# A change to a kernel

A Trainium2 kernel in raw Bass. Each change is traced through the code before it is run; then its result is given, and at the end why.

## The inputs

From the reference program:

~~~python
D_MODEL = 1024
BATCH = 1
SEQ = 2048
DEPTH = 1
DEC_BATCH = 8
DEC_SEQ = 8
PAST_LEN = 1024
PAGE_SIZE = 128
D_MIX = D_MODEL
H_M = 5
HD_M = 128
D_M = H_M * HD_M
H_A = 6
HD_A = 64
D_A = H_A * HD_A
CONV_W = 4
MLSTM_CHUNK = 64
DILATED_PATTERNS = ((128, 1), (512, 4), (2048, 16))
MAX_WINDOW = 2048
D_FF = ((8 * D_MODEL + 767) // 768) * 256
N_IN = 4 * D_M + 2 * H_M + 3 * D_A
EPS = 1e-6
kernel_name = "hymba_mlstm_dilated_swa_decoder_step"
_drawn_inputs = setup_inputs
def setup_inputs(seed: int = 0) -> dict:
    key = jax.random.key(seed)
    ks = jax.random.split(key, 24)
    f32 = jnp.float32
    wb = min(MAX_WINDOW, PAST_LEN)
    def nrm(k, shape, s=1.0):
        return s * jax.random.normal(k, shape, f32)
    return {
        "x_prompt": nrm(ks[0], (BATCH, SEQ, D_MODEL)),
        "x_sample": nrm(ks[1], (DEC_BATCH, DEC_SEQ, D_MODEL)),
        "cache_kv": nrm(ks[2], (DEPTH, DEC_BATCH, wb, 2, H_A, HD_A)),
        "state_C": nrm(ks[3], (DEPTH, DEC_BATCH, H_M, HD_M, HD_M), 0.05),
        "state_n": nrm(ks[4], (DEPTH, DEC_BATCH, H_M, HD_M), 0.1),
        "state_m": nrm(ks[5], (DEPTH, DEC_BATCH, H_M), 0.5),
        "state_conv": nrm(ks[6], (DEPTH, DEC_BATCH, CONV_W - 1, 2 * D_M)),
        "g_mix_pre": 1.0 + nrm(ks[7], (DEPTH, D_MODEL), 0.02),
        "g_mix_post": 1.0 + nrm(ks[8], (DEPTH, D_MODEL), 0.02),
        "g_ffn_pre": 1.0 + nrm(ks[9], (DEPTH, D_MODEL), 0.02),
        "g_ffn_post": 1.0 + nrm(ks[10], (DEPTH, D_MODEL), 0.02),
        "w_in": nrm(ks[11], (DEPTH, D_MODEL, N_IN), D_MODEL ** -0.5),
        "b_gates": jnp.concatenate(
            [nrm(ks[12], (DEPTH, H_M), 0.1),
             jnp.linspace(3.0, 6.0, H_M, dtype=f32)[None] + nrm(ks[13], (DEPTH, H_M), 0.1)], axis=-1),
        "w_conv": nrm(ks[14], (DEPTH, CONV_W, 2 * D_M), CONV_W ** -0.5),
        "g_mh": 1.0 + nrm(ks[15], (DEPTH, D_M), 0.02),
        "w_out": nrm(ks[16], (DEPTH, D_MIX, D_MODEL), D_MIX ** -0.5),
        "w_gate": nrm(ks[17], (DEPTH, D_MODEL, D_FF), D_MODEL ** -0.5),
        "w_up": nrm(ks[18], (DEPTH, D_MODEL, D_FF), D_MODEL ** -0.5),
        "w_down": nrm(ks[19], (DEPTH, D_FF, D_MODEL), D_FF ** -0.5),
    }
def setup_inputs(seed=0):
    import zlib
    import numpy as np
    out = dict(_drawn_inputs(seed))
    spreads = {}
    factors = {'g_mix_post': 3.604, 'g_ffn_pre': 3.429, 'g_ffn_post': 5.047, 'g_mh': 3.737}
    for name, (base, spread) in spreads.items():
        noise = np.random.default_rng([zlib.crc32(name.encode()), seed]).standard_normal(out[name].shape)
        drawn = base * np.exp(spread * noise) if base else spread * noise
        out[name] = __import__('jax').numpy.asarray(drawn.astype(out[name].dtype))
    for name, factor in factors.items():
        out[name] = (out[name] * factor).astype(out[name].dtype)
    return out
~~~

## The kernel

This version passes the check below. Parts that the changes do not touch are left out, as marked.

~~~python
from contextlib import ExitStack
import concourse.bass as bass
from concourse import mybir
F32 = mybir.dt.float32
BF16 = mybir.dt.bfloat16
ALU = mybir.AluOpType
ACT = mybir.ActivationFunctionType
ds = bass.ds
P = 128
D_MODEL = 1024
SEQ = 2048
DEC_BATCH = 8
DEC_SEQ = 8
PAST_LEN = 1024
H_M, HD_M = 5, 128
H_A, HD_A = 6, 64
D_M = H_M * HD_M
D_A = H_A * HD_A
CONV_W = 4
HIST = CONV_W - 1
D_FF = ((8 * D_MODEL + 767) // 768) * 256
EPS = 1e-6
NSAMP = DEC_BATCH * DEC_SEQ
# ... lines 24 to 27 left out
CHUNK = 512
# ... lines 29 to 34 left out
PAIRS = H_A // 2
# ... lines 36 to 38 left out
SEGMENTS = TILES + DEC_BATCH
FAR = PAST_LEN - 512
FAR_STRIDE = 16
FAR_TILES = FAR * DEC_SEQ // FAR_STRIDE // P
NEAR_TILES = (PAST_LEN - FAR) // P
# ... lines 44 to 49 stand in the diff
        (self.x_prompt, self.x_sample, self.cache_kv, self.state_C, self.state_n, self.state_m, self.state_conv,
         self.g_mix_pre, self.g_mix_post, self.g_ffn_pre, self.g_ffn_post, self.w_in, self.b_gates, self.w_conv, self.g_mh,
# ... lines 52 to 57 left out
class Sems:
    def __init__(self, nc):
        self._nc, self._taken = nc, []
    def new(self, *names):
# ... lines 62 to 73 left out
    for slot in range(2):
        body(slot, slot, P, 0, slot == 0)
    with engine.Fori(1, TILES // 2) as pair:
        for slot in range(2):
            body(pair * 2 + slot, slot, P, pair, False)
    body(SAMPLE_TILE, 0, NSAMP, TILES // 2, False)
def product(pe, out, w_hi, w_lo, x_hi, x_lo, first, last, in_parts=False):
    pe.matmul(out, w_hi, x_hi, start=first, stop=False, skip_group_check=in_parts)
    pe.matmul(out, w_hi, x_lo, start=False, stop=False, skip_group_check=in_parts)
    return pe.matmul(out, w_lo, x_hi, start=False, stop=last, skip_group_check=in_parts)
DILATIONS = (1, 4, 16)
BAND = (2 * P, 2 * P, P)
# ... lines 86 to 88 left out
VROW = 2 * 2 * (HD_A + 1)
def pattern_units():
    units = []
    for pair in range(PAIRS):
# ... lines 93 to 102 left out
CLASSES = DILATIONS[2]
# ... lines 104 to 115 left out
def cached_rows(queue, g, tile, loaded, b, first):
    cols = slice(first, first + D_A)
# ... lines 118 to 122 left out
def stage_inputs_and_prompt_attention(nc, g, sems):
# ... lines 124 to 135 left out
    PT, PROBS, STAGES, AHEAD, LOWS, SORTS = 3, 3, 3, 3, 8, 8
    SOFT_AT = (13, 14, 15)
    SOFT_PARTS = (slice(0, 12 * P), slice(12 * P, NTOK))
    stores_before = lambda slot, step: (step - slot + STAGES - 1) // STAGES
    with ExitStack() as ctx:
        sb = lambda n, s, d=F32, to=ctx: to.enter_context(nc.sbuf_tensor(n, s, d))
        pb = lambda n, w=CHUNK, to=ctx: to.enter_context(nc.psum_tensor(n, [P, w], F32))
        keys = g.a_keys[:, :].bitcast(BF16).rearrange("p (i q a n) -> p i q a n", i=2, q=PAIRS, a=2)
        k_hi, k_lo = keys[:, 0, :, :, :], keys[:, 1, :, :, :]
# ... lines 145 to 171 left out
        probs = [sb(f"a_probs{i}", [P, CHUNK]) for i in range(PROBS)]
        pt_hi = [sb(f"a_pt_hi{i}", [P, CHUNK], BF16) for i in range(PT)]
        pt_lo = [sb(f"a_pt_lo{i}", [P, CHUNK], BF16) for i in range(PT)]
        bias = [g.m_w_raw0[:, i * 4:(i + 1) * 4, :].rearrange("p (h a) c -> p h (a c)", h=2) for i in range(2)]
        stage = [sb(f"a_stage{i}", [P, 4, 2, ROW]) for i in range(STAGES)]
        low = sb("a_low", [P, LOWS, 4])
        ps_s = [pb(f"a_ps_s{i}") for i in range(2)]
        ps_t = [pb(f"a_ps_t{i}") for i in range(2)]
        ps_o = [pb(f"a_ps_o{i}") for i in range(2)]
# ... lines 181 to 219 left out
        with nc.Block() as block:
# ... lines 221 to 389 left out
                def scores(u):
                    pair, pat, a, q_tiles = units[u]
                    if u % per_pair == 0:
                        pe.wait_ge(q_done, (pair + 1) * n_q if pair else 1)
                    if u == AHEAD:
                        pe.wait_ge(q_done, n_q)
                    if pat == 2 and units[u - 1][1] != 2:
                        pe.wait_ge(q_sorted, (pair + 1) * SORTS)
                    if u >= 2:
                        pe.wait_ge(s_done, u - 1)
                    at = 0
                    for r, b in q_tiles:
                        n = len(key_blocks(pat, r, b))
                        q = (q_cls[:, a, r * P:(r + 1) * P] if pat == 2 else
                             query_tile(q_st[pair % 2][:, a, 0:SEQ], pat, r, b))
                        for k, first in ((k_hi, True), (k_lo, False)):
                            mm = nc.tensor.matmul(ps_s[u % 2][:, at:at + n * P], q, key_run(k[:, pair, a, :], pat, r, b + 1 - n, n),
                                                  start=first, stop=not first)
                        at += n * P
                    mm.then_inc(s_ready, 1)
# ... lines 410 to 419 left out
                def weigh_values(u):
                    pair, pat, a, q_tiles = units[u]
                    k = sequence_of(u)
                    if u == 0 or sequence_of(u - 1) != k:
                        pe.wait_ge(v_in[k % 2], value_loads(k) * 16)
                        if k and k % 3 == 0:
                            pe.wait_ge(v_more, k // 3 * CLASSES // 2 * 16)
                    pe.wait_ge(p_done, u + 1)
                    if u >= 2:
                        pe.wait_ge(o_kept, u - 1)
                    at = 0
                    for j, (r, b) in enumerate(q_tiles):
                        out = ps_o[u % 2][:, j * (HD_A + 1):(j + 1) * (HD_A + 1)]
                        blocks = key_blocks(pat, r, b)
                        for i, (kr, kb) in enumerate(blocks):
                            tile = v[k % 2][:, kb * DILATIONS[pat] + kr, :].rearrange("p (i a c) -> p i a c", i=2, a=2)
                            here = slice(at, at + P)
                            mm = product(nc.tensor, out, pt_hi[u % PT][:, here], pt_lo[u % PT][:, here], tile[:, 0, a, :],
                                         tile[:, 1, a, :], i == 0, i == len(blocks) - 1)
                            at += P
                    mm.then_inc(pv_done, 1)
# ... lines 441 to 477 left out
            def _(act):
# ... lines 479 to 557 left out
                def soften(part, step):
                    cols = SOFT_PARTS[part]
# ... lines 560 to 619 left out
            def _(dve):
# ... lines 621 to 629 left out
                def keep_lower(t):
                    cols = slice(t * P, t * P + rows_of(t))
# ... lines 632 to 644 left out
                def keep_rows(t):
# ... lines 646 to 662 left out
                    nc.vector.tensor_copy(kv[s][:, 0:D_A].rearrange("p (h d) -> p h d", h=H_A), once).then_inc(kv_done, 1)
# ... lines 664 to 667 left out
                    nc.vector.tensor_copy(vb[s][:, :, 0, :, 0:HD_A], rows).then_inc(vh_done, 1)
                    dve.wait_ge(vh_done, t + 1)
                    nc.vector.tensor_tensor(vb[s][:, :, 1, :, 0:HD_A], rows, vb[s][:, :, 0, :, 0:HD_A], ALU.subtract).then_inc(v_done, 1)
                def keep_keys(t):
                    if t == TILES:
                        dve.wait_ge(k_turned, t + 1)
                        nc.vector.tensor_copy(g.k_new[:, :], ps_kt[:, 0:PAIRS * NSAMP]).then_inc(k_done, 1)
                        return
                    dve.wait_ge(k_high, t + 1)
                    nc.vector.tensor_tensor(key_tile(k_lo, t), turned_keys, key_tile(k_hi, t), ALU.subtract).then_inc(k_done, 1)
                def keep_queries(pair, i):
                    nth, (c0, n) = pair * n_q + i, CHUNKS[i]
                    dve.wait_ge(q_hi_done, nth + 1)
                    st = q_st[pair % 2]
                    for a in range(2):
                        src = ps_q[nth % 2][a * HD_A:(a + 1) * HD_A, 0:n]
# ... lines 684 to 691 stand in the diff
                    last.then_inc(q_done, 1)
                def mask_scores(u):
# ... lines 694 to 701 left out
                    dve.wait_ge(s_ready, u + 1)
                    at = 0
                    for j, (r, b) in enumerate(q_tiles):
                        n = len(key_blocks(pat, r, b)) * P
                        off = BAND[pat] - n
                        last = nc.vector.tensor_tensor_reduce(
# ... lines 708 to 710 left out
                    last.then_inc(s_done, 1)
# ... lines 712 to 764 left out
TAB_LOG, TAB_SIZE = 0, 4
# ... lines 766 to 773 left out
def stage_sample_and_gates(nc, g, sems):
    NEW = CACHE_TILES * P
    BIG = CHUNK // P
    with ExitStack() as ctx:
        sb = lambda n, s, d=F32: ctx.enter_context(nc.sbuf_tensor(n, s, d))
        pb = lambda n, s: ctx.enter_context(nc.psum_tensor(n, s, F32))
        two = lambda n, s, d=F32: [sb(f"{n}{i}", s, d) for i in range(2)]
        k_raw = [g.s_k_raw0, sb("s_k_raw1", [P, CACHE_TILES, D_A])]
# ... lines 782 to 793 stand in the diff
        lf, soft, b_sum = row("g_lf"), row("g_soft"), row("g_b_sum")
# ... lines 795 to 804 left out
        own = sb("g_own", [H_M, H_M, SEGMENTS])
# ... lines 806 to 808 left out
        ps_big = [pb(f"s_ps_big{i}", [P, CHUNK]) for i in range(2)]
# ... lines 810 to 819 stand in the diff
            "g_tab_in", "g_carries_in", "g_zeroed", "g_gates_turned", "g_tables_done", "g_f_copied", "g_lf_done",
            "g_m_done", "g_b_done", "g_ends_done", "g_decay_log", "g_decay_exp", "g_rows_exp", "g_log_u_done", "g_u_done",
            "g_log_w_done", "g_log_e_done", "g_own_done", "g_decay_ready", "g_tok_ready", "g_tok_done", "g_out_dma")
# ... lines 823 to 832 stand in the diff
        with nc.Block() as block:
            @block.sync
            def _(sp):
                def keys(b):
                    cached_rows(sp, g, k_raw[b % 2], k_in[b % 2], b, 0)
                def values(b):
                    cached_rows(sp, g, v[b % 2], v_in[b % 2], b, D_A)
                    sp.dma_start(v[b % 2][0:DEC_SEQ, CACHE_TILES, :], g.kv_sample[ds(b * DEC_SEQ, DEC_SEQ), D_A:])\
                        .then_inc(v_in[b % 2], 16)
                keys(1)
                conv_src = g.w_conv.rearrange("i (c p) -> i c p", p=P)
                for i in range(CONV_W):
                    sp.dma_start(conv_rows[i * 2 * H_M:(i + 1) * 2 * H_M, :], conv_src[i, :, :]).then_inc(tab_in, 16)
                sp.dma_start(gain_rows, g.g_mh).then_inc(tab_in, 16)
                sp.dma_start(hist_rows, g.state_conv).then_inc(tab_in, 16)
                sp.dma_start(n_rows, g.state_n).then_inc(tab_in, 16)
                values(0)
                with nc.allow_non_contiguous_dma(reason="a transposed state of 40 numbers"):
                    sp.dma_start(m_state[:, :], g.state_m.rearrange("b h -> h b")).then_inc(carries_in, 16)
                sp.dma_start(b_sum[:, :], g.carries).then_inc(carries_in, 16)
                sp.dma_start(own[:, :, :], g.own_head).then_inc(carries_in, 16)
                sp.wait_ge(k_turned, PAIRS)
                keys(2)
                values(1)
                sp.wait_ge(k_turned, 2 * PAIRS)
                keys(3)
                for b in range(2, DEC_BATCH):
                    if b + 2 < DEC_BATCH:
                        sp.wait_ge(k_turned, (b + 1) * PAIRS)
                        keys(b + 2)
                    sp.wait_ge(o_ready, b - 1)
# ... lines 864 to 874 left out
            def _(pool):
# ... lines 876 to 879 left out
            def _(pe):
# ... lines 881 to 883 left out
                def turn_tables():
                    pe.wait_ge(tab_in, 7 * 16)
                    n = CONV_W * 2 * H_M
                    nc.tensor.transpose(ps_o[:, 0:n], conv_rows, g.ident[0:n, 0:n])
                    nc.tensor.transpose(ps_o[:, 64:64 + H_M], gain_rows, g.ident[0:H_M, 0:H_M])
                    n = DEC_BATCH * H_M
                    nc.tensor.transpose(ps_o[:, 128:128 + n], n_rows, g.ident[0:n, 0:n])
                    n = DEC_BATCH * HIST
                    for c in range(2 * H_M):
                        mm = nc.tensor.transpose(ps_o[:, 256 + c * n:256 + (c + 1) * n], hist_rows[:, c * P:(c + 1) * P],
                                                 g.ident[0:n, 0:n])
                    mm.then_inc(gates_turned, 1)
# ... lines 896 to 909 left out
                def turn_k(b, slot, nth, pair):
                    if pair == 0:
                        hold(k_in[slot], (nth + 1) * (FAR_TILES + 1) * 16)
                    i, bank = b * PAIRS + pair, (slot * PAIRS + pair) % 2
                    hold(big_done, max(i - 1, 0))
                    hold(small_done, max(i - 1, 0))
                    for tile in range(CACHE_TILES):
                        to = ps_big[bank] if tile < BIG else ps_small[bank]
                        at = tile % BIG * P
                        mm = nc.tensor.transpose(to[:, at:at + P], k_raw[slot][:, tile, pair * P:(pair + 1) * P],
# ... lines 920 to 944 stand in the diff
                    hold(o_kept, b)
# ... lines 946 to 953 stand in the diff
                    if more == 2:
                        turn_k(b + 2, slot, nth + 1, 0)
                    if b == DEC_BATCH - 1:
                        for i in range(EARLY_GROUPS, len(groups)):
# ... lines 958 to 974 stand in the diff
                            turn_tokens(i)
                for pair in range(PAIRS):
                    turn_k(0, 0, 0, pair)
                for pair in range(PAIRS - 1):
                    turn_k(1, 1, 0, pair)
                scores(0, 0)
                turn_k(1, 1, 0, PAIRS - 1)
                turn_tables()
                batches(attend)
# ... lines 984 to 991 stand in the diff
                        nc.scalar.activation(k_hi[slot][:, pair, CHUNK:NEW], ps_small[bank][:, 0:NEW - CHUNK],
                                             ACT.Copy).then_inc(small_hi, 1)
                def exponential(b, slot):
                    act.wait_ge(s_done, b * 2 + 2)
                    nc.scalar.activation(probs[slot][:, :], probs[slot][:, :], ACT.Exp, bias=low[slot][:, 1:2], scale=-1.0,
                                         accum_out=den[slot][:, :]).then_inc(exp_done, 1)
                def token_row(at, src):
# ... lines 999 to 1017 stand in the diff
                        act.wait_ge(m_done, 1 + DEC_BATCH)
# ... lines 1019 to 1021 left out
                        token_row(ROW_W, log_w[:, :])
# ... lines 1023 to 1044 stand in the diff
                                                ALU.subtract).then_inc(big_done, 1)
# ... lines 1046 to 1068 stand in the diff
                    dve.wait_ge(exp_done, b + 1)
                    nc.vector.reciprocal(rden[slot][:, :], den[slot][:, :]).then_inc(rden_done, 1)
                    dve.wait_ge(rden_done, b + 1)
                    nc.vector.tensor_scalar(probs[slot][:, :], probs[slot][:, :], rden[slot][:, 0:1], None,
                                            ALU.mult).then_inc(p_done, 1)
                def keep_tables():
                    dve.wait_ge(gates_turned, 1)
                    taps = ps_o[:, 0:CONV_W * 2 * H_M].rearrange("p (i j h) -> p h j i", i=CONV_W, j=2)
                    conv = tab[:, :, TAB_CONV:TAB_CONV + 2 * CONV_W].rearrange("p h (j i) -> p h j i", j=2)
                    nc.vector.tensor_scalar(conv[:, :, 0, :], taps[:, :, 0, :], 0.5, None, ALU.mult)
                    nc.vector.tensor_scalar(conv[:, :, 1, :], taps[:, :, 1, :], 0.5 * K_SCALE, None, ALU.mult)
                    nc.vector.tensor_scalar(tab[:, :, TAB_GAIN], ps_o[:, 64:64 + H_M], 0.5, None, ALU.mult)
                    nc.vector.tensor_copy(tab[:, :, TAB_N:], ps_o[:, 128:128 + DEC_BATCH * H_M].rearrange("p (b h) -> p h b", h=H_M))
                    hist = ps_o[:, 256:256 + 2 * H_M * DEC_BATCH * HIST].rearrange("p (j h r) -> p j h r", j=2, h=H_M)
                    for j in range(2):
                        at = TAB_HIST + j * DEC_BATCH * HIST
                        last = nc.vector.tensor_copy(tab[:, :, at:at + DEC_BATCH * HIST], hist[:, j, :, :])
                    last.then_inc(tables_done, 1)
                def log_forget():
                    dve.wait_ge(g.soft_done, 7)
                    dve.wait_ge(f_copied, 1)
                    nc.vector.scalar_tensor_tensor(lf[:, :], fgate[:, :], 0.0, soft[:, :], ALU.min, ALU.subtract).then_inc(lf_done, 1)
# ... lines 1091 to 1096 left out
                def sample_maxima():
                    for s in range(DEC_BATCH):
                        here = slice(SEQ + s * DEC_SEQ, SEQ + (s + 1) * DEC_SEQ)
# ... lines 1100 to 1117 left out
                def log_inputs():
                    dve.wait_ge(zeroed, 3)
                    nc.vector.tensor_tensor(stack[0:H_M, :], gates[0:H_M, :], b_sum[:, :], ALU.subtract).then_inc(log_u_done, 1)
                    nc.vector.tensor_tensor(u[:, :], b_sum[:, :], m, ALU.subtract).then_inc(u_done, 1)
# ... lines 1122 to 1131 left out
                def keep_decays():
                    dve.wait_ge(decay_ready, 1)
                    nc.vector.tensor_copy(tab[:, :, TAB_DECAY:TAB_DECAY + SEGMENTS],
                                          ps_small[0][:, 0:H_M * SEGMENTS].rearrange("p (h s) -> p h s", h=H_M))
                def keep_tokens(i):
                    group = groups[i]
                    n = P if group[0] < TILES else NSAMP
                    dve.wait_ge(tok_ready, i + 1)
                    src = TOK_BANKS[i][0:n, 0:len(group) * P].rearrange("p (t q r) -> p r t q", t=len(group), q=TAB_SIZE)
                    dst = tab[0:n, :, group[0] * TAB_SIZE:(group[-1] + 1) * TAB_SIZE]
                    nc.vector.tensor_copy(dst.rearrange("p h (t q) -> p h t q", q=TAB_SIZE), src[:, 0:H_M, :, :]).then_inc(tok_done, 1)
# ... lines 1143 to 1152 stand in the diff
                        running_sum()
# ... lines 1154 to 1160 left out
                    if b == 4:
# ... lines 1162 to 1167 stand in the diff
                prepare(1, 1)
                dve.wait_ge(g.s_bias_in, 16)
                mask_scores(0, 0)
                normalise(0, 0)
                nc.vector.tensor_copy(fgate[:, :], gates[F_GATE_ROW:GATE_ROWS, :]).then_inc(f_copied, 1)
                keep_tables()
                log_forget()
                batches(attend)
                dve.wait_ge(zeroed, 3)
# ... lines 1177 to 1192 stand in the diff
def stage_mlstm(nc, g, sems):
# ... lines 1194 to 1197 left out
    with ExitStack() as ctx:
        sb = lambda n, s, d=F32: ctx.enter_context(nc.sbuf_tensor(n, s, d))
        pb = lambda n, s: ctx.enter_context(nc.psum_tensor(n, s, F32))
        two = lambda n, s, d=F32: [sb(f"{n}{i}", s, d) for i in range(2)]
# ... lines 1202 to 1225 left out
        den, rden, ss, msq, ms, rs, r = [two(f"m_{n}", [P, 1]) for n in ("den", "rden", "ss", "msq", "ms", "rs", "r")]
# ... lines 1227 to 1240 left out
        ps_p = halves(g.mix_y[0])
        ps_s, ps_k, ps_i, ps_n, ps_u, ps_h = [pb(f"m_ps_{n}", [P, CHUNK]) for n in "skinuh"]
# ... lines 1243 to 1269 left out
        SAMPLE_COL = TILES * TAB_SIZE
# ... lines 1271 to 1277 left out
        with nc.Block() as block:
            @block.sync
            def _(sp):
# ... lines 1281 to 1288 left out
                for h in heads:
# ... lines 1290 to 1302 left out
                    for j in range(2):
                        sp.wait_ge(conv_kept, h * 2 + j + 1)
                        cols = slice(h * P + j * D_M, (h + 1) * P + j * D_M)
# ... lines 1306 to 1976 left out
PAIR = 2 * CHUNK
N_PAIRS = SEQ // PAIR
PAIR_TILES = PAIR // P
HK = KT // 2
PART = 2
PARTS = HIDDEN_TILES // PART
UNITS = N_PAIRS * HIDDEN_TILES
# ... lines 1984 to 1990 left out
DOWN_ORDER = list(range(PAIR_TILES // 2, PAIR_TILES)) + list(range(PAIR_TILES // 2))
# ... lines 1992 to 1997 left out
    first = q * PAIR + second * CHUNK
# ... lines 1999 to 2005 left out
        sb = lambda n, s, d=F32: ctx.enter_context(nc.sbuf_tensor(n, s, d))
        two = lambda n, s, d=F32: [sb(f"{n}{i}", s, d) for i in range(2)]
        mix_s = g.mix_s
        mix_a_hi, mix_a_lo = two("o_mix_a_hi", [P, PAIRS, P], BF16), two("o_mix_a_lo", [P, PAIRS, P], BF16)
# ... lines 2010 to 2284 left out
def stage_ffn(nc, g, sems):
    HALVES = D_MODEL // CHUNK
    NEAR, AWAY, SAMPLE = range(3)
# ... lines 2288 to 2298 left out
    with ExitStack() as ctx:
        sb = lambda n, s, d=F32: ctx.enter_context(nc.sbuf_tensor(n, s, d))
        two = lambda n, s, d=F32: [sb(f"{n}{i}", s, d) for i in range(2)]
# ... lines 2302 to 2333 left out
        pb = lambda n, w: ctx.enter_context(nc.psum_tensor(n, [P, w], F32))
# ... lines 2335 to 2359 left out
        def h_at(h, i, rows, n=0):
# ... lines 2361 to 2888 left out
def shape_constants():
    import numpy as np
    far_away = -1e30
    slopes = 2.0 ** (-8.0 * np.arange(1, H_A + 1) / H_A)
# ... lines 2893 to 2898 left out
    for pat, dil in enumerate(DILATIONS):
        order = np.array(key_order(pat))
        keys = np.concatenate([order - P, order]) if BAND[pat] > P else order
        dist = np.arange(P)[:, None] - keys[None, :]
        bands.append(np.where((dist >= 0) & (dist <= P), dist * dil, -1))
    dist = np.concatenate(bands, axis=1)
    bias = np.stack([np.where(dist >= 0, -s * dist, far_away) for s in slopes])
    far = [FAR_STRIDE * (j // DEC_SEQ) + j % DEC_SEQ for j in range(FAR_TILES * P)]
# ... lines 2907 to 2913 stand in the diff
    member = (a[:, None] // DEC_SEQ == np.arange(DEC_BATCH)[None, :])
    chunk_of = np.concatenate([np.arange(SEQ) % P, a % DEC_SEQ]) != 0
    own = np.zeros((H_M, H_M, SEGMENTS))
    for h in range(H_M):
        own[h, h] = 1.0
    return {
        "ident": np.eye(P), "attn_bias": bias, "sample_bias": sbias, "causal": causal,
# ... lines 2921 to 2923 left out
def build(nc, dram):
    with ExitStack() as ctx:
# ... lines 2926 to 2932 left out
        sb = lambda scope, n, s, d=F32: scope.enter_context(nc.sbuf_tensor(n, s, d))
        g.ident = sb(ctx, "ident", [P, P])
# ... lines 2935 to 2939 left out
        with ExitStack() as kept, ExitStack() as mix:
# ... lines 2941 to 2943 left out
            g.k_new = sb(kept, "k_new_then_mix_s", [P, PAIRS * NSAMP])
            g.mix_s = [g.k_new[:, i * PAIRS * NSAMP // 2:(i + 1) * PAIRS * NSAMP // 2].bitcast(BF16) for i in range(2)]
# ... lines 2946 to 2955 stand in the diff
                    g.a_keys = sb(prompt, "a_keys", [P, 2 * D_A * SEQ // P])
                    g.a_w_raw = g.a_keys[:, 0:KT * (2 * H_M + 3 * D_A)].rearrange("p (k c) -> p k c", k=KT)
                    g.a_w_in = sems.new(*(f"a_w_in{k}" for k in range(KT)))
# ... lines 2959 to 2970 left out
            g.mix_y = [mix.enter_context(nc.psum_tensor(f"m_ps_then_y{i}", [P, D_MODEL], F32)) for i in range(1)]
# ... lines 2972 to 2976 left out
            single0, single1, pair2, pair4 = sems.new("o_raw_in0", "o_raw_in1", "o_raw_in23", "o_raw_in45")
# ... lines 2978 to 3007 left out
~~~

## The check

Each version is built for the chip and then run in the instruction-level simulator with its race detector on. The run must end, and the outputs must be finite and agree with the reference within bounds. A version can fail by a data race, a semaphore race, a deadlock, NaN or inf, wrong values, a read of memory that it has not written, or a refusal by the build. The simulator fills memory that was never written with NaN and refuses most reads of bytes that still belong to an earlier tile.

## Change 1, to the kernel above

~~~diff
--- before.py
+++ after.py
@@ -44,6 +44,10 @@
 CACHE_TILES = FAR_TILES + NEAR_TILES
 KEYS = CACHE_TILES * P + DEC_SEQ
 HT = H_A * DEC_SEQ
+Q_ROWS = 2 * DEC_SEQ
+ROW_TILE = 32
+Q_TILES = (H_A // 2 - 1) * ROW_TILE + Q_ROWS
+OWN_Q = H_A // 2 * DEC_BATCH * Q_ROWS
 CONSTANTS = ("ident", "attn_bias", "sample_bias", "causal", "sample_causal", "member", "carries", "own_head")
 class Program:
     def __init__(self, dram):
@@ -684,8 +688,8 @@
                         last = nc.vector.scalar_tensor_tensor(st[HD_A:P, a, c0:c0 + n], src, HD_A ** -0.5, st[0:HD_A, a, c0:c0 + n],
                                                               ALU.mult, ALU.subtract)
                         if n < CHUNK:
-                            at = pair * (DEC_BATCH * HT + 2 * DEC_SEQ)
-                            own = g.q_pairs[a * HD_A:(a + 1) * HD_A, at:at + DEC_BATCH * HT]
+                            at = pair * DEC_BATCH * Q_ROWS
+                            own = g.q_pairs[a * HD_A:(a + 1) * HD_A, at:at + DEC_BATCH * Q_ROWS]
                             own = own.rearrange("p (b c) -> p b c", b=DEC_BATCH)[:, :, a * DEC_SEQ:(a + 1) * DEC_SEQ]
                             last = nc.vector.tensor_scalar(own, src.rearrange("p (b t) -> p b t", b=DEC_BATCH), HD_A ** -0.5, None,
                                                            ALU.mult)
@@ -782,12 +786,12 @@
         v = two("s_v", [P, CACHE_TILES + 1, D_A])
         bias = g.s_bias
         k_hi, k_lo = two("s_k_hi", [P, PAIRS, KEYS], BF16), two("s_k_lo", [P, PAIRS, KEYS], BF16)
-        q_hi, q_lo = two("s_q_hi", [P, PAIRS, HT], BF16), two("s_q_lo", [P, PAIRS, HT], BF16)
-        probs = two("s_probs", [HT, KEYS])
-        low = two("s_low", [HT, 2])
-        den, rden = two("s_den", [HT, 1]), two("s_rden", [HT, 1])
-        p_t = two("s_p_t", [P, (CACHE_TILES + 1) * HT])
-        o_rows = two("s_o_rows", [2 * DEC_SEQ, D_A])
+        q_hi, q_lo = sb("s_q_hi", [P, OWN_Q + Q_ROWS], BF16), sb("s_q_lo", [P, OWN_Q + Q_ROWS], BF16)
+        probs = two("s_probs", [Q_TILES, KEYS])
+        low = two("s_low", [Q_TILES, 2])
+        den, rden = two("s_den", [Q_TILES, 1]), two("s_rden", [Q_TILES, 1])
+        p_t = two("s_p_t", [P, (CACHE_TILES + 1) * Q_TILES])
+        o_rows = two("s_o_rows", [Q_TILES, P])
         mix_a_hi, mix_a_lo = g.mix_s
         gates = g.gates
         row = lambda n, w=NTOK: sb(n, [H_M, w])
@@ -810,10 +814,12 @@
         ps_small = [pb(f"s_ps_small{i}", [P, CHUNK]) for i in range(2)]
         ps_s = [pb(f"s_ps_s{i}", [P, CHUNK]) for i in range(2)]
         ps_p, ps_o = pb("s_ps_p", [P, CHUNK]), pb("s_ps_o", [P, CHUNK])
-        (k_in1, v_in0, v_in1, k_turned, big_hi, small_hi, big_done, small_done, q_high, ready, s_ready, s_done, exp_done,
+        ps_new = ps_small[0][0:DEC_SEQ, NEW - CHUNK:NEW - CHUNK + Q_TILES]
+        O_GROUPS = ((ps_o, 0, DEC_BATCH - 2), (ps_s[0], DEC_BATCH - 2, DEC_BATCH))
+        (k_in1, v_in0, v_in1, k_turned, big_hi, small_hi, big_done, small_done, q_high, q_split, new_high, ready, s_ready, s_done, exp_done,
          rden_done, p_done, p_turned, p_kept, o_ready, o_kept, o_turned, o_hi, o_lo) = sems.new(
-            "s_k_in1", "s_v_in0", "s_v_in1", "s_k_turned", "s_big_hi", "s_small_hi", "s_big_done", "s_small_done", "s_q_high",
-            "s_operands_ready", "s_s_ready", "s_s_done", "s_exp_done", "s_rden_done", "s_p_done", "s_p_turned", "s_p_kept",
+            "s_k_in1", "s_v_in0", "s_v_in1", "s_k_turned", "s_big_hi", "s_small_hi", "s_big_done", "s_small_done", "s_q_high", "s_q_split",
+            "s_new_high", "s_new_ready", "s_s_ready", "s_s_done", "s_exp_done", "s_rden_done", "s_p_done", "s_p_turned", "s_p_kept",
             "s_o_ready", "s_o_kept", "s_o_turned", "s_o_hi", "s_o_lo")
         (tab_in, carries_in, zeroed, gates_turned, tables_done, f_copied, lf_done, m_done, b_done, ends_done, decay_log,
          decay_exp, rows_exp, log_u_done, u_done, log_w_done, log_e_done, own_done, decay_ready, tok_ready, tok_done, out_dma) = sems.new(
@@ -823,10 +829,14 @@
         k_in, v_in = [g.s_k_in0, k_in1], [v_in0, v_in1]
         prompt = lambda r: r[:, 0:SEQ].rearrange("h (s n) -> h s n", n=P)
         sample = lambda r: r[:, SEQ:].rearrange("h (s n) -> h s n", n=DEC_SEQ)
-        by_head = "p (b q a t) -> p a q b t"
         TOK_BANKS = [ps_big[0], ps_big[1], ps_small[1], ps_big[0], ps_big[1]]
         groups = [list(range(t, t + 4)) for t in range(0, TILES, 4)] + [[TILES]]
         EARLY_GROUPS = 3
+        def own_tokens(mix_a, rows, pair, b0, b1):
+            return mix_a[rows, pair * NSAMP + b0 * DEC_SEQ:pair * NSAMP + b1 * DEC_SEQ].rearrange("p (b t) -> p b t", t=DEC_SEQ)
+        def own_output(bank, rows, a, pair, n):
+            at = pair * ROW_TILE + a * DEC_SEQ
+            return bank[rows, 0:n * Q_TILES].rearrange("p (b c) -> p b c", b=n)[:, :, at:at + DEC_SEQ]
         def batches(step):
             for b in range(DEC_BATCH):
                 step(b, b % 2, b // 2, min(DEC_BATCH - 1 - b, 2))
@@ -920,25 +930,36 @@
                                                  g.ident[:, :])
                     mm.then_inc(k_turned, 1)
                 def scores(b, slot):
+                    if b == 0:
+                        pe.wait_ge(q_split, 1)
                     hold(big_done, b * PAIRS + PAIRS)
                     hold(small_done, b * PAIRS + PAIRS)
                     hold(ready, b + 1)
                     hold(s_done, b * 2)
-                    for pair in range(PAIRS):
-                        for half, (c0, c1) in enumerate(((0, CHUNK), (CHUNK, KEYS))):
-                            mm = product(nc.tensor, ps_s[half][0:HT, 0:c1 - c0], q_hi[slot][:, pair, :], q_lo[slot][:, pair, :],
-                                         k_hi[slot][:, pair, c0:c1], k_lo[slot][:, pair, c0:c1], pair == 0,
-                                         pair == PAIRS - 1)
+                    for half, (c0, c1) in enumerate(((0, CHUNK), (CHUNK, KEYS))):
+                        for q, k in ((q_hi, k_hi), (q_hi, k_lo), (q_lo, k_hi)):
+                            for pair in range(PAIRS):
+                                at = (pair * DEC_BATCH + b) * Q_ROWS
+                                mm = nc.tensor.matmul(ps_s[half][pair * ROW_TILE:(pair + 1) * ROW_TILE, 0:c1 - c0],
+                                                      q[:, at:at + ROW_TILE], k[slot][:, pair, c0:c1], start=q is q_hi and k is k_hi,
+                                                      stop=q is q_lo)
                     mm.then_inc(s_ready, 1)
                 def turn_rows(b, slot):
                     pe.wait_ge(o_kept, b + 1)
                     if b == 0:
                         pe.wait_ge(tables_done, 1)
-                    for pair in range(PAIRS):
-                        at = b * HT + pair * 2 * DEC_SEQ
-                        mm = nc.tensor.transpose(ps_o[:, at:at + 2 * DEC_SEQ], o_rows[slot][:, pair * P:(pair + 1) * P],
-                                                 g.ident[0:2 * DEC_SEQ, 0:2 * DEC_SEQ])
-                    mm.then_inc(o_turned, 1)
+                    bank, first, _ = O_GROUPS[b >= DEC_BATCH - 2]
+                    nc.tensor.transpose(bank[:, (b - first) * Q_TILES:(b - first + 1) * Q_TILES], o_rows[slot][:, :],
+                                        g.ident[0:Q_TILES, 0:Q_TILES]).then_inc(o_turned, 1)
+                def weigh_values(slot, tiles):
+                    for tile in tiles:
+                        n = P if tile < CACHE_TILES else DEC_SEQ
+                        for pair in range(PAIRS):
+                            cols = slice(pair * P, (pair + 1) * P)
+                            at = tile * Q_TILES + pair * ROW_TILE
+                            mm = nc.tensor.matmul(ps_p[pair * ROW_TILE:pair * ROW_TILE + Q_ROWS, 0:P], p_t[slot][0:n, at:at + Q_ROWS],
+                                                  v[slot][0:n, tile, cols], start=tile == 0, stop=tile == CACHE_TILES)
+                    return mm
                 def attend(b, slot, nth, more):
                     if more:
                         scores(b + 1, 1 - slot)
@@ -946,8 +967,8 @@
                     hold(p_done, b + 1)
                     for tile in range(CACHE_TILES + 1):
                         n = P if tile < CACHE_TILES else DEC_SEQ
-                        mm = nc.tensor.transpose(ps_p[0:n, tile * HT:(tile + 1) * HT], probs[slot][:, tile * P:tile * P + n],
-                                                 g.ident[0:HT, 0:HT])
+                        to = ps_p[:, tile * Q_TILES:(tile + 1) * Q_TILES] if tile < CACHE_TILES else ps_new
+                        mm = nc.tensor.transpose(to, probs[slot][:, tile * P:tile * P + n], g.ident[0:Q_TILES, 0:Q_TILES])
                     mm.then_inc(p_turned, 1)
                     if b:
                         turn_rows(b - 1, 1 - slot)
@@ -958,17 +979,12 @@
                             turn_tokens(i)
                     hold(p_kept, b + 1)
                     hold(v_in[slot], (nth + 1) * (FAR_TILES + 2) * 16)
-                    for pair in range(PAIRS):
-                        cols = slice(pair * P, (pair + 1) * P)
-                        for tile in range(CACHE_TILES + 1):
-                            n = P if tile < CACHE_TILES else DEC_SEQ
-                            own_heads = slice(tile * HT + pair * 2 * DEC_SEQ, tile * HT + (pair + 1) * 2 * DEC_SEQ)
-                            mm = nc.tensor.matmul(ps_p[0:2 * DEC_SEQ, cols], p_t[slot][0:n, own_heads], v[slot][0:n, tile, cols], start=(tile == 0),
-                                                  stop=(tile == CACHE_TILES), skip_group_check=True)
-                        if pair == PAIRS - 1:
-                            mm.then_inc(o_ready, 1)
-                        if more == 2 and pair < PAIRS - 1:
-                            turn_k(b + 2, slot, nth + 1, pair + 1)
+                    weigh_values(slot, range(CACHE_TILES // 2))
+                    if more == 2:
+                        turn_k(b + 2, slot, nth + 1, 1)
+                    weigh_values(slot, range(CACHE_TILES // 2, CACHE_TILES + 1)).then_inc(o_ready, 1)
+                    if more == 2:
+                        turn_k(b + 2, slot, nth + 1, 2)
                     if b == DEC_BATCH - 2:
                         spread_decays()
                         for i in range(EARLY_GROUPS):
@@ -984,8 +1000,8 @@
                 turn_rows(DEC_BATCH - 1, (DEC_BATCH - 1) % 2)
             @block.scalar
             def _(act):
-                def keep_k(b, slot):
-                    for pair in range(PAIRS):
+                def keep_k(b, slot, pairs=range(PAIRS)):
+                    for pair in pairs:
                         bank = (slot * PAIRS + pair) % 2
                         act.wait_ge(k_turned, b * PAIRS + pair + 1)
                         nc.scalar.activation(k_hi[slot][:, pair, 0:CHUNK], ps_big[bank][:, :], ACT.Copy).then_inc(big_hi, 1)
@@ -999,19 +1015,29 @@
                     act.wait_ge(zeroed, 3)
                     scale = -1.0 if at == ROW_M else 1.0
                     nc.scalar.activation(stack[at:at + H_M, :], src, ACT.Exp, scale=scale).then_inc(rows_exp, 1)
+                def keep_outputs(group):
+                    bank, b0, b1 = O_GROUPS[group]
+                    act.wait_ge(o_turned, b1)
+                    for a in range(2):
+                        rows = slice(a * HD_A, (a + 1) * HD_A)
+                        for pair in range(PAIRS):
+                            nc.scalar.activation(own_tokens(mix_a_hi, rows, pair, b0, b1), own_output(bank, rows, a, pair, b1 - b0),
+                                                 ACT.Copy).then_inc(o_hi, 1)
                 def attend(b, slot, nth, more):
                     act.wait_ge(p_turned, b + 1)
-                    new = CACHE_TILES * HT
+                    new = CACHE_TILES * Q_TILES
                     nc.scalar.activation(p_t[slot][:, 0:new], ps_p[:, 0:new], ACT.Copy)
-                    nc.scalar.activation(p_t[slot][0:DEC_SEQ, new:], ps_p[0:DEC_SEQ, new:new + HT], ACT.Copy).then_inc(p_kept, 1)
+                    nc.scalar.activation(p_t[slot][0:DEC_SEQ, new:], ps_new, ACT.Copy).then_inc(p_kept, 1)
+                    if more == 2:
+                        keep_k(b + 2, slot, [0])
                     if more:
                         exponential(b + 1, 1 - slot)
                     if more == 2:
-                        keep_k(b + 2, slot)
+                        keep_k(b + 2, slot, range(1, PAIRS))
                     act.wait_ge(o_ready, b + 1)
                     if b >= 2:
                         act.wait_ge(o_turned, b - 1)
-                    nc.scalar.activation(o_rows[slot][:, :], ps_p[0:2 * DEC_SEQ, 0:D_A], ACT.Copy).then_inc(o_kept, 1)
+                    nc.scalar.activation(o_rows[slot][:, :], ps_p[0:Q_TILES, 0:P], ACT.Copy).then_inc(o_kept, 1)
                     if b == 3:
                         act.wait_ge(decay_log, 1)
                         nc.scalar.activation(decay[:, :], decay[:, :], ACT.Exp).then_inc(decay_exp, 1)
@@ -1023,22 +1049,18 @@
                     if b == 5:
                         act.wait_ge(log_e_done, 1)
                         token_row(ROW_E, log_e[:, :])
+                    if b == DEC_BATCH - 1:
+                        keep_outputs(0)
                 keep_k(0, 0)
                 keep_k(1, 1)
                 exponential(0, 0)
                 nc.scalar.activation(soft[:, :], gates[SOFT_ROW:, :], ACT.Copy).then_inc(g.soft_done, 1)
                 batches(attend)
-                act.wait_ge(o_turned, DEC_BATCH)
-                for a in range(2):
-                    rows = slice(a * HD_A, (a + 1) * HD_A)
-                    out = ps_o[rows, 0:DEC_BATCH * HT].rearrange(by_head, q=PAIRS, a=2, t=DEC_SEQ)
-                    for pair in range(PAIRS):
-                        to = mix_a_hi[rows, pair * NSAMP:(pair + 1) * NSAMP].rearrange("p (b t) -> p b t", t=DEC_SEQ)
-                        nc.scalar.activation(to, out[:, a, pair, :, :], ACT.Copy).then_inc(o_hi, 1)
+                keep_outputs(1)
             @block.vector
             def _(dve):
-                def prepare(b, slot):
-                    for pair in range(PAIRS):
+                def prepare(b, slot, pairs=range(PAIRS)):
+                    for pair in pairs:
                         bank, at = (slot * PAIRS + pair) % 2, b * PAIRS + pair + 1
                         dve.wait_ge(big_hi, at)
                         nc.vector.tensor_tensor(k_lo[slot][:, pair, 0:CHUNK], ps_big[bank][:, :], k_hi[slot][:, pair, 0:CHUNK],
@@ -1046,23 +1068,25 @@
                         dve.wait_ge(small_hi, at)
                         nc.vector.tensor_tensor(k_lo[slot][:, pair, CHUNK:NEW], ps_small[bank][:, 0:NEW - CHUNK],
                                                 k_hi[slot][:, pair, CHUNK:NEW], ALU.subtract).then_inc(small_done, 1)
+                def split_queries():
+                    own_q = g.q_pairs[:, 0:OWN_Q + Q_ROWS]
+                    nc.vector.tensor_copy(q_hi[:, :], own_q).then_inc(q_high, 1)
+                    dve.wait_ge(q_high, 1)
+                    nc.vector.tensor_tensor(q_lo[:, :], own_q, q_hi[:, :], ALU.subtract).then_inc(q_split, 1)
                 def prepare_new(b, slot):
                     if b >= 2:
                         dve.wait_ge(s_ready, b - 1)
                     k_new = g.k_new[:, :].rearrange("p (q n) -> p q n", q=PAIRS)[:, :, ds(b * DEC_SEQ, DEC_SEQ)]
-                    own_q = g.q_pairs[:, 0:PAIRS * DEC_BATCH * HT].rearrange("p (q n) -> p q n", q=PAIRS)[:, :, ds(b * HT, HT)]
-                    nc.vector.tensor_copy(k_hi[slot][:, :, NEW:], k_new)
-                    nc.vector.tensor_copy(q_hi[slot][:, :, :], own_q).then_inc(q_high, 1)
-                    dve.wait_ge(q_high, b + 1)
-                    nc.vector.tensor_tensor(k_lo[slot][:, :, NEW:], k_new, k_hi[slot][:, :, NEW:], ALU.subtract)
-                    nc.vector.tensor_tensor(q_lo[slot][:, :, :], own_q, q_hi[slot][:, :, :], ALU.subtract).then_inc(ready, 1)
+                    nc.vector.tensor_copy(k_hi[slot][:, :, NEW:], k_new).then_inc(new_high, 1)
+                    dve.wait_ge(new_high, b + 1)
+                    nc.vector.tensor_tensor(k_lo[slot][:, :, NEW:], k_new, k_hi[slot][:, :, NEW:], ALU.subtract).then_inc(ready, 1)
                 def mask_scores(b, slot):
                     dve.wait_ge(s_ready, b + 1)
                     for half, (c0, c1) in enumerate(((0, CHUNK), (CHUNK, KEYS))):
                         if half:
                             dve.wait_ge(s_done, b * 2 + 1)
                         nc.vector.tensor_tensor_reduce(
-                            probs[slot][:, c0:c1], ps_s[half][0:HT, 0:c1 - c0], bias[:, c0:c1], -1.0,
+                            probs[slot][:, c0:c1], ps_s[half][0:Q_TILES, 0:c1 - c0], bias[:, c0:c1], -1.0,
                             low[slot][:, 0:1] if half else 3e38, ALU.add, ALU.min, low[slot][:, half:half + 1])\
                             .then_inc(s_done, 1)
                 def normalise(b, slot):
@@ -1143,10 +1167,13 @@
                 def attend(b, slot, nth, more):
                     if more:
                         mask_scores(b + 1, 1 - slot)
+                    if more == 2:
+                        prepare_new(b + 2, slot)
+                        prepare(b + 2, slot, [0])
+                    if more:
                         normalise(b + 1, 1 - slot)
                     if more == 2:
-                        prepare(b + 2, slot)
-                        prepare_new(b + 2, slot)
+                        prepare(b + 2, slot, range(1, PAIRS))
                     if b == 0:
                         running_maximum()
                     if b == 1:
@@ -1162,6 +1189,7 @@
                         own_decays()
                         dve.wait_ge(u_done, 1)
                         log_weights(u, m_in, log_e, log_e_done)
+                split_queries()
                 prepare_new(0, 0)
                 prepare(0, 0)
                 prepare_new(1, 1)
@@ -1177,16 +1205,13 @@
                 keep_decays()
                 for i in range(len(groups)):
                     keep_tokens(i)
-                dve.wait_ge(o_hi, 2 * PAIRS)
-                for a in range(2):
-                    rows = slice(a * HD_A, (a + 1) * HD_A)
-                    out = ps_o[rows, 0:DEC_BATCH * HT].rearrange(by_head, q=PAIRS, a=2, t=DEC_SEQ)
-                    for pair in range(PAIRS):
-                        here = slice(pair * NSAMP, (pair + 1) * NSAMP)
-                        nc.vector.tensor_tensor(mix_a_lo[rows, here].rearrange("p (b t) -> p b t", t=DEC_SEQ),
-                                                out[:, a, pair, :, :],
-                                                mix_a_hi[rows, here].rearrange("p (b t) -> p b t", t=DEC_SEQ),
-                                                ALU.subtract).then_inc(o_lo, 1)
+                for group, (bank, b0, b1) in enumerate(O_GROUPS):
+                    dve.wait_ge(o_hi, (group + 1) * 2 * PAIRS)
+                    for a in range(2):
+                        rows = slice(a * HD_A, (a + 1) * HD_A)
+                        for pair in range(PAIRS):
+                            nc.vector.tensor_tensor(own_tokens(mix_a_lo, rows, pair, b0, b1), own_output(bank, rows, a, pair, b1 - b0),
+                                                    own_tokens(mix_a_hi, rows, pair, b0, b1), ALU.subtract).then_inc(o_lo, 1)
 def pattern_rows(queue, g, tile, loaded, t):
     queue.dma_start(tile[:, :, :].rearrange("p (a h) c -> p a (h c)", a=len(DILATIONS)),
                     g.comb_dram[:, ds(t * P, P), :].rearrange("a p c -> p a c")).then_inc(loaded, 16)
@@ -2907,7 +2932,8 @@
     keys = np.array(far + list(range(FAR, PAST_LEN + DEC_SEQ)))
     dist = (PAST_LEN + np.arange(DEC_SEQ))[:, None] - keys[None, :]
     w = weight_log(dist)
-    sbias = np.concatenate([np.where(w > far_away / 2, w - s * dist, far_away) for s in slopes])
+    sbias = [np.where(w > far_away / 2, w - s * dist, far_away) for s in slopes]
+    sbias = np.concatenate([sbias[2 * pair + a] for pair in range(PAIRS) for _ in range(ROW_TILE // Q_ROWS) for a in range(2)])[:Q_TILES]
     causal = np.where(np.arange(P)[:, None] <= np.arange(P)[None, :], 0.0, far_away)
     a = np.arange(NSAMP)
     sees = (a[:, None] <= a[None, :]) & (a[:, None] // DEC_SEQ == a[None, :] // DEC_SEQ)
@@ -2946,10 +2972,10 @@
             with ExitStack() as early:
                 g.gates = sb(early, "gates", [SOFT_ROW + H_M, NTOK])
                 g.soft_done = sems.new("g_soft_done")[0]
-                g.q_pairs = sb(early, "q_pairs", [P, PAIRS * DEC_BATCH * HT + (PAIRS - 1) * 2 * DEC_SEQ])
+                g.q_pairs = sb(early, "gain_then_q_pairs", [P, D_MODEL])
                 shared = sb(early, "w_q_then_keys", [P, CACHE_TILES * D_A + KEYS])
                 g.s_k_raw0 = shared[:, 0:CACHE_TILES * D_A].rearrange("p (t c) -> p t c", t=CACHE_TILES)
-                g.s_bias = shared[0:HT, CACHE_TILES * D_A:]
+                g.s_bias = shared[0:Q_TILES, CACHE_TILES * D_A:]
                 g.a_w_q = shared[:, 0:KT * D_A].bitcast(BF16).rearrange("p (i k c) -> p i k c", i=2, k=KT)
                 g.s_k_in0, g.s_bias_in = sems.new("s_k_in0", "s_bias_in")
                 with ExitStack() as prompt:
~~~

### Trace

1. Hunks in order.
- Constants: Q_ROWS=16, ROW_TILE=32, Q_TILES=2*32+16=80, OWN_Q=3*8*16=384. From the code, FAR_TILES=512*8/16/128=2, NEAR_TILES=4, CACHE_TILES=6, KEYS=776.
- keep_queries: `at` and the widths of `g.q_pairs`.
- Sample buffers: one q_hi/q_lo of 400 columns, probs/low/den/rden of 80 partitions, p_t of 560 columns, o_rows [80,128].
- PSUM names: `ps_new` in ps_small[0], O_GROUPS over ps_o and ps_s[0]; semaphores q_split and new_high.
- Helpers own_tokens and own_output.
- PE: scores, turn_rows, weigh_values and attend, with turn_k pairs 1 and 2 moved.
- ACT: partial keep_k, keep_outputs, p_t and o_rows copies.
- DVE: split_queries, prepare_new, mask_scores, attend order, final low parts.
- Host: sbias rows. build: q_pairs [P,1024], s_bias 80 rows.

2. Queries. Pair p, batch b occupies columns (8p+b)*16, with half a at +8a. The largest start in scores is (2*8+7)*16=368, and 368+32=400=OWN_Q+Q_ROWS, in range. Who writes columns 384:400 and the zero halves? The clearing lines are left out. The old tile also depended on clearing outside its scattered blocks. Its width was 1184 and is now 1024, so a hidden 1024-column use still fits. Nothing printed contradicts full coverage, but this rests on an unseen line.

3. Space per partition. q_pairs loses 160*4=640 bytes. The query splits go from 4*288=1152 to 2*800=1600. p_t grows 2*(560-336)*4=1792. o_rows loses 2*(384-128)*4=2048. The sample stage grows by 192 net, which the q_pairs shrink covers.

4. Scores. Each output is `ps_s[half][pair * ROW_TILE:(pair + 1) * ROW_TILE, ...]`, at starts 0, 32 and 64, legal column tiles. `start` is true only on (q_hi,k_hi). Can pair 1's start erase pair 0's bits? By the Trainium skill's PSUM page, the zero region on trn2 is the bank times the written quadrants, and the pairs use different quadrants. Widths are 512 and 264, each within a bank. Rows 0:96 are written and mask_scores reads 0:80. Rows 16:32 hold the next batch's or next pair's queries, finite and unused.

5. Bias. Each pair contributes two copies of (a=0,a=1) of 8 rows, so 32 rows; the 96 rows are cut to 80. Row 32p+8a+t has slope 2p+a, matching the queries. The left-out DMA targets g.s_bias, whose 80 rows agree with the array.

6. Value product. p_t column tile*80+32p selects 16 rows into ps_p[32p:32p+16,0:128]. Both weigh_values calls together cover tiles 0..6; start falls on 0 and stop on 6. Between them turn_k writes big/small banks, not ps_p. ACT then reads ps_p[0:80,0:128], including rows 16:32 and 48:64. Were those written? The six tile transposes wrote `ps_p[:, 0:480]` on all 128 partitions, so they are finite stale probabilities. own_output picks only 32p+8a..+8.

7. Output groups. Six batches take 480 columns of ps_o; batches 6 and 7 take 0:160 of ps_s[0]. Is ps_s[0] still in use? turn_rows(6) is in attend(7) after `hold(p_done, b + 1)` with 8, which follows mask_scores(7). keep_outputs(0) waits o_turned>=6, while later turns go to ps_s[0]. DVE waits o_hi>=6, then 12. ACT's group 1 and DVE's group 0 use different banks. mix_a_hi aliases g.k_new, but prepare_new(7) ran in DVE attend(5), ahead of scores(7) and p_done 8. This closes.

8. Progress, b=0. PE scores(1) needs six small_done and ready 2, both from the DVE prologue. DVE mask_scores(1), prepare_new(2) (s_ready>=1, met), then prepare(2,0,[0]) waits big_hi. PE gives that through turn_k(2,0,1,0) after p_turned; ACT copies p_t, then keep_k(2,[0]), then exponential(1). PE pair 1 (i=7) needs big_done>=6 and pair 2 (i=8) needs 7; 7 is prepare of pair 0, placed before normalise(1). A middle trip b=3 repeats this with i=15..17. At b=6 and 7 no turn_k is made and the new waits vanish. No cycle appears.

9. Slot reuse. The cached-key columns of k_hi[slot] for b+2 are overwritten after p_turned b+1, later in PE order than scores(b). Its new-key columns and k_lo for b+2 follow the s_ready>=b+1 wait, now taken first. o_rows keeps `act.wait_ge(o_turned, b - 1)`. q_hi is written once, and q_split is awaited before scores(0). These close.

10. ps_new is ps_small[0][0:8,256:336]. turn_k fills columns 0:256 of that bank, so the bytes are disjoint. Is the PE write itself safe? Before it, scores(b+1) holds small_done>=(b+2)*3, so ACT and DVE have finished the cached keys there for b<=6. That direction closes.

11. The other direction: what keeps PE off ps_small[0] while ACT reads ps_new? ACT, after p_turned b+1, copies 480 columns of ps_p and then `nc.scalar.activation(p_t[slot][0:DEC_SEQ, new:], ps_new, ...)`, which raises p_kept. PE after p_turned runs turn_rows(b-1) and then `turn_k(b + 2, slot, nth + 1, 0)`. At b=0: i=6, bank=(0*3+0)%2=0, waits big_done>=5, small_done>=5 and k_in. It writes ps_big[0] four times and then ps_small[0] twice, on all quadrants. `hold(p_kept, b + 1)` comes only later. turn_rows waits o_kept b, which ACT raised before this trip's copies. Nothing orders the PE write against the ACT read, in one bank and quadrant 0. The same holds at b=2 and 4; odd b uses bank 1. The PSUM page calls exactly this a PSUM_COLLISION, even on disjoint columns.

12. A second place, b=6 to 7. spread_decays comes in PE attend(6), and keep_decays on DVE reads `ps_small[0][:, 0:H_M * SEGMENTS]`, 120 columns, after decay_ready. PE attend(7) transposes into ps_new after p_done 8, which DVE raised before keep_decays, with no printed wait for keep_decays. ACT's ps_new read can also coincide with it. The same bank again lacks an order.

13. How likely is actual overlap? At b=0 ACT first spends roughly (172+480)/1.2=543 ns on ps_p, then about 210 ns on ps_new. PE spends four 128-wide transposes before its two small-bank writes. Depending on the fp32 transpose time and on k_in, those writes fall before, within or after ACT's window. The Trainium skill does not give an fp32 transpose time here, so a clean run by timing remains possible.

14. Weighing. Arithmetic, layout, space and progress close, except for the unseen clearing of q_pairs. The unordered bank sharing through ps_new is the fault met first, at b=0, with no semaphore covering it; keep_decays against attend(7) ranks second. The forecast is a PSUM bank conflict reported as a race, tempered by the byte-disjoint columns and the chance that timing separates them.

Verdict before the run: it fails with a data race (chance of passing: 45 in 100).

### Result

The version failed with a data race.

~~~text
PsumBankConflict: PSUM bank conflict (core 0): Activation READ(s_ps_small0) and the earlier PE WRITE(s_ps_small0) both use PSUM bank 2, partitions 0-31, and nothing orders them: the earlier instruction is PE instruction #3902 and engine Activation is only synchronized with PE instructions through #3896.
Prior Instruction I-8454 :  PE Matmult out=[dt.float32@s_ps_small0_set+128:[[512, 128], [1, 128]]] in=[dt.float32@ident_set:[[128, 128], [1, 128]], dt.float32@w_q_then_keys_set+1920:[[3080, 128], [1, 128]]] start_tensor_calc=True stop_tensor_calc=True is_transpose=True tile_size=(128, 128) tile_position=(0, 0)  update:S[s_k_turned]++1
Current Instruction I-9049 : ACT Activation out=[dt.float32@s_p_t0_set+480:[[560, 8], [1, 80]]] in=[dt.float32@s_ps_small0_set+256:[[512, 8], [1, 80]], 0, 1, 0] func=ActivationFunctionType.Copy  update:S[s_p_kept]++1
~~~

## Trying a fix

Step 11 found this. PE #3896 is the transpose that raises `p_turned` at b=0, and #3902 is the sixth of `turn_k(2, 0, 1, 0)`, writing columns 128:256. I-9049 reads columns 256:336 of the same bank. Step 12's `keep_decays` clash needs mending too.

~~~diff
--- before.py
+++ after.py
@@ -815,5 +815,6 @@
         ps_s = [pb(f"s_ps_s{i}", [P, CHUNK]) for i in range(2)]
         ps_p, ps_o = pb("s_ps_p", [P, CHUNK]), pb("s_ps_o", [P, CHUNK])
-        ps_new = ps_small[0][0:DEC_SEQ, NEW - CHUNK:NEW - CHUNK + Q_TILES]
+        ps_new = [bank[0:DEC_SEQ, NEW - CHUNK:NEW - CHUNK + Q_TILES]
+                  for bank in [ps_small[1 - i % 2] for i in range(DEC_BATCH - 1)] + [ps_s[1]]]
         O_GROUPS = ((ps_o, 0, DEC_BATCH - 2), (ps_s[0], DEC_BATCH - 2, DEC_BATCH))
         (k_in1, v_in0, v_in1, k_turned, big_hi, small_hi, big_done, small_done, q_high, q_split, new_high, ready, s_ready, s_done, exp_done,
@@ -968,5 +969,5 @@
                     for tile in range(CACHE_TILES + 1):
                         n = P if tile < CACHE_TILES else DEC_SEQ
-                        to = ps_p[:, tile * Q_TILES:(tile + 1) * Q_TILES] if tile < CACHE_TILES else ps_new
+                        to = ps_p[:, tile * Q_TILES:(tile + 1) * Q_TILES] if tile < CACHE_TILES else ps_new[b]
                         mm = nc.tensor.transpose(to, probs[slot][:, tile * P:tile * P + n], g.ident[0:Q_TILES, 0:Q_TILES])
                     mm.then_inc(p_turned, 1)
@@ -1028,5 +1029,5 @@
                     new = CACHE_TILES * Q_TILES
                     nc.scalar.activation(p_t[slot][:, 0:new], ps_p[:, 0:new], ACT.Copy)
-                    nc.scalar.activation(p_t[slot][0:DEC_SEQ, new:], ps_new, ACT.Copy).then_inc(p_kept, 1)
+                    nc.scalar.activation(p_t[slot][0:DEC_SEQ, new:], ps_new[b], ACT.Copy).then_inc(p_kept, 1)
                     if more == 2:
                         keep_k(b + 2, slot, [0])
~~~

Pair 0 of batch b+2 turns in small bank `slot`, while `ps_new[b]` lies in the other; pair 1 returns there only after `p_kept`. Batch 6 leaves `ps_small[1]` before the tokens arrive. Batch 7 uses `ps_s[1]`, drained before `p_done` 8, leaving the decays alone. No wait or space is added. Risks are the interleaved value groups, unseen uses of `ps_s[1]`, and the clearing of `q_pairs`, none reached or settled by this message. Chance of passing: 77 in 100.

The patched version passed the check.

The patched version passed, but was not run on a chip. It cures both bank sharings that steps 11 and 12 found, adds no wait, and keeps pair 0's turn overlapping the copy; no run tested the `ps_s[1]` choice alone. The forecast's "none reached" is false for `q_pairs`: `split_queries` reads columns 0:400 before `scores(0)`, so the failing run had read them. The printed lines show no other place to mend.

## Why change 1 failed

The rule is that accesses of two engines to one PSUM bank and quadrant must be ordered, whichever columns are touched; the check and the Trainium skill's PSUM page agree. Before the change, the new-key tile lay in `ps_p`, seven tiles of 48 columns, and PE wrote that bank again only after `hold(p_kept, b + 1)`. On a chip, accesses that overlap in time would raise `PSUM_COLLISION`, status 1004, with wrong read data (not run).

The trace in hindsight. Step 11 decided it. Step 12's second pair, `keep_decays` against `attend(7)`, also recounts as unordered; the failing run ended before it, and the patched version lacks it because the last trip's tile uses `ps_s[1]`.

Step 13 is false for this check: "a clean run by timing remains possible". The check asks for order, not for overlap in time. Step 14 repeats the mistake when it tempers the forecast by timing and by the byte-disjoint columns.

Step 2 rested on left-out clearing lines. The patched version leaves the query lines as they were and passes, which bears that step out.

To carry over. When a tile that outgrew its PSUM bank is parked in spare columns of another, list every access that another engine makes to the same bank and quadrant, and find what orders it against the tile's write and against the tile's read. Disjoint columns do not help.
